# A change to a kernel

A Trainium2 kernel in raw Bass. Each change is traced through the code before it is run; then its result is given, and at the end why.

## The inputs

From the reference program:

~~~python
D_MODEL = 1024
BATCH = 1
SEQ = 256
DEPTH = 1
D_MIX = D_MODEL
ATTN_WIDTH = D_MIX // 2
N_DIFF_HEADS = 4
DIFF_HEAD_DIM = ATTN_WIDTH // (2 * N_DIFF_HEADS)
DIFF_V_DIM = 2 * DIFF_HEAD_DIM
ATTN_QK = N_DIFF_HEADS * 2 * DIFF_HEAD_DIM
POOL_WIDTH = D_MIX - ATTN_WIDTH
POOL_WINDOWS = (2, 4, 8, 16)
N_POOL_GROUPS = len(POOL_WINDOWS)
POOL_GROUP_DIM = POOL_WIDTH // N_POOL_GROUPS
D_IN_PROJ = 2 * ATTN_QK + ATTN_WIDTH + POOL_WIDTH
ROPE_THETA = 500000.0
ROPE_DIM = DIFF_HEAD_DIM // 4
Q_BLOCK = 128
N_EXPERTS = 32
TOP_K = 4
D_EXPERT = D_MODEL
SWIGLU_LIMIT = 7.0
SWIGLU_ALPHA = 1.702
MOE_BLOCK = 128
PLE_DIM = 256
EPS = 1e-6
N_Q_HEADS = 8
N_KV_HEADS = 2
GROUP = N_Q_HEADS // N_KV_HEADS
HEAD_DIM = 64
ROT_DIM = HEAD_DIM // 4
WINDOW = 128
ATTN_BLOCK = 128
ATTN_WIDTH_2 = N_Q_HEADS * HEAD_DIM
KV_WIDTH = N_KV_HEADS * HEAD_DIM
HGRN_HEADS = 4
HGRN_KEY_DIM = 128
HGRN_VAL_DIM = 128
HGRN_KEY_WIDTH = HGRN_HEADS * HGRN_KEY_DIM
HGRN_WIDTH = HGRN_HEADS * HGRN_VAL_DIM
def setup_inputs(seed=0):
    out = dict(first_inputs(seed))
    for name, value in second_inputs(seed + 1).items():
        if name != "x":
            out[name + "_2"] = value
    return out
def setup_inputs(seed=0):
    import zlib
    import numpy as np
    out = dict(_drawn_inputs(seed))
    spreads = {}
    factors = {'lam_k2': 5.372,
     'b_gate': 3.732,
     'b_up': 8.0,
     'b_down': 6.212,
     'ple_gate_norm': 6.747,
     'ple_post_norm': 5.24,
     'norm1_w_2': 4.134,
     'q_norm_w_2': 8.0,
     'k_norm_w_2': 7.299,
     'attn_sinks_2': 200.0,
     'hgrn_lower_bounds_2': 2.836,
     'hgrn_norm_w_2': 20.326,
     'b_router_group_2': 64.0,
     'b_router_expert_2': 64.0,
     'norm2_w_2': 8.0,
     'w_router_group_2': 3.638,
     'w_router_expert_2': 3.527,
     'w_gate_experts_2': 3.305,
     'w_up_experts_2': 3.115,
     'w_down_experts_2': 3.111}
    for name, (base, spread) in spreads.items():
        noise = np.random.default_rng([zlib.crc32(name.encode()), seed]).standard_normal(out[name].shape)
        drawn = base * np.exp(spread * noise) if base else spread * noise
        out[name] = __import__('jax').numpy.asarray(drawn.astype(out[name].dtype))
    for name, factor in factors.items():
        out[name] = (out[name] * factor).astype(out[name].dtype)
    return out
~~~

## The kernel

This version passes the check below. Parts that the changes do not touch are left out, as marked.

~~~python
import math
from contextlib import ExitStack
import numpy as np
import concourse.bass as bass
from concourse import mybir
from concourse.bass import ds
F32 = mybir.dt.float32
I32 = mybir.dt.int32
BF16 = mybir.dt.bfloat16
ALU = mybir.AluOpType
ACT = mybir.ActivationFunctionType
X = mybir.AxisListType.X
P = 128
T = 256
TT = T // P
D = 1024
DC = D // P
EPS = 1e-6
NEG = -1.0e30
E = 32
CAP, CAP2 = 64, 32
CAPS = (CAP, CAP2)
ROUNDS = (T // CAP, T // CAP2)
# ... lines 24 to 35 left out
def two_blocks(nc, w, out):
    ctx = ExitStack()
    sems = {}
    def sem(name):
        if name not in sems:
            sems[name] = ctx.enter_context(nc.semaphore(name))
        return sems[name]
    def sb(name, shape, dt=F32):
        return ctx.enter_context(nc.sbuf_tensor(name, shape, dt))
    with ctx:
        ring = sb("ring", [P, SLOTS, SLOT])
        h = sb("h", [P, TT, D])
        xs = sb("xs", [P, TT, D])
        xT = sb("xT", [P, DC, T])
        Z = sb("Z", [P, TT, 4864])
# ... lines 51 to 59 left out
        iota = sb("iota", [P, CAP])
# ... lines 61 to 84 left out
        def bank(k):
            return ps[:, k, :]
# ... lines 87 to 92 left out
        sc0 = scr[:, 4096:5120].rearrange("p (g k) -> p g k", k=P)
        tmp = scr[:, 5120:6144]
        wT = scr[:, 6144:7680].rearrange("p (g q) -> p g q", q=P)
        poolT = scr[:, 7680:8704].rearrange("p (g t) -> p g t", t=T)
        poolM = Z[:, 0, 2048:4096].rearrange("p (s g t) -> p s g t", s=2, g=4)
# ... lines 98 to 104 stand in the diff
        wrt = moe[:, 0:256].rearrange("p (c e) -> p c e", c=DC)
        wrt2 = scr[:, 5120:5632].rearrange("p (c e) -> p c e", c=DC)
        part = scr[:, 2048:2304]
        STRIPS = (4, 2)
        hT = xs[:, :, :].rearrange("p a n -> p (a n)").rearrange("p (c t) -> p c t", t=T)
        squares_out = scr[:, 6400:8448].rearrange("p (a n) -> p a n", a=TT)
        TURN_BANKS = ((2, 3, 6, 7), (0, 1, 2, 3))
        logit = moe[:, 288:360].rearrange("p (a e) -> p a e", a=TT)
        msk, gat, eqs, pre = (moe[:, 360 + 64 * k:424 + 64 * k].rearrange("p (a e) -> p a e", a=TT) for k in range(4))
        rank = moe[:, 616:1128].rearrange("p (a r) -> p a r", a=TT)
        top = moe[:, 1128:1144].rearrange("p (a k) -> p a k", a=TT)
        few = moe[:, 1144:1256]
        one_hot = moe[:, 1256:1384].rearrange("p (a s) -> p a s", a=TT)
        gated = moe[:, 1384:1640].rearrange("p (a n) -> p a n", a=TT)
        back = moe[:, 1640:1896]
# ... lines 120 to 126 stand in the diff
        x_picked, x_hid, x_g, x_t, x_h, x_back = (spare[:, 256 * k:256 * (k + 1)] for k in range(6))
# ... lines 128 to 134 stand in the diff
            src = w[name][0].rearrange("(p c) n -> p c n", p=P)
            return src[:, :, lo:lo + n], src.shape[1], n
        PARTS = (K, Q, U, V)
        PART_LO = {Q: 0, K: 512, V: 1024, U: 1536}
        front = [cols("w_in", PART_LO[part], 512) for part in PARTS]
# ... lines 140 to 143 left out
        def chunks(name, lo, n):
            return w[name][0].rearrange("(c p) n -> p c n", p=P)[:, :, lo:lo + n], DC, n
        middle = [(chunks("w_ple_gate", 0, 512), 3), (chunks("w_ple_gate", 512, 512), 4),
                  (chunks(W2, 0, 512), 6), (chunks(W2, 512, 256), 8), (chunks(W2, 768, 512), 10),
                  (chunks(W2, 1280, 512), 12), (chunks(W2, 1792, 512), 14), (chunks(W2, 2304, 512), 16),
                  (chunks(W2, 2816, 512), 18), (chunks(W2, 3328, 512), 20), (chunks(W2, 3840, 512), 22),
                  (chunks(W2, 4352, 512), 24), (cols("w_branch_attn_2", 0, 1024), 28),
# ... lines 151 to 156 left out
        HC = (4, 2)
# ... lines 158 to 163 left out
        def expert_loads(k, e, s0):
            def src(name, text, **sizes):
                return w[name][0, ds(e, 1)].rearrange(text, p=P, **sizes)
            if k == 0:
                loads = []
                for i, name in enumerate((GATES[0], UPS[0])):
                    for q in range(2):
                        v = src(name, "a (p c) n -> p (a c n)")
                        loads.append((s0 + 2 * i + q, ring[:, s0 + 2 * i + q, :], v[:, SLOT * q:SLOT * (q + 1)]))
                v = src(DOWNS[0], "a (j p c) n -> p j (a c n)", j=2)
# ... lines 174 to 177 left out
            for i, name in enumerate((GATES[1], UPS[1])):
                loads.append((s0 + i, ring[:, s0 + i, :], src(name, "a (p c) n -> p (a c n)")))
            loads.append((s0 + 2, ring[:, s0 + 2, :], src(DOWNS[1], "a (p j) n -> p (a j n)")))
            return loads
        LOADS = ((1,) * 6, (1,) * 3)
        LAST = ({"gate": 1, "up": 3, "down": 5}, {"gate_up": 1, "down": 2})
        PAIR = (1, 2)
        NEXT = (["one_hot", "one_hot", "bias", "picked"], ["one_hot", "one_hot", "picked"])
        OWN = (["gated", "gated", "gate_min", "clip", "prod", "hidden", "hid"], ["gated", "gated", "prod", "hidden"])
        AHEAD = ("one_hot", "picked", "rows", "gathered", "turned")
        STEPS = {"act": ["rows", "sigmoid", "back", "hid", "y"], "pe": ["gathered", "turned", "back", "hid", "scattered"]}
# ... lines 189 to 220 left out
        hq, fg = Z[:, 0, 3840:4864], Z[:, 1, 3840:4864]
# ... lines 222 to 226 left out
        g_sig = [Z[:, a, 3328:3840] for a in range(TT)]
# ... lines 228 to 238 left out
        def _(sp):
# ... lines 240 to 242 left out
            for s, (src, c, n) in enumerate(front):
                per = c // FRONT_PIECES[s]
                for part in range(FRONT_PIECES[s]):
                    r = slice(part * per, (part + 1) * per)
                    sp.dma_start(slot(s, c, n)[:, r, :], src[:, r, :]).then_inc(sem("first_half") if s == part == 0 else full[s], 16)
# ... lines 248 to 254 left out
            for k, name in enumerate(("ffn_norm", "norm2_w_2", "ple_gate_norm", "norm1_w_2")):
                late(gchunk[:, k, :], w[name][0].rearrange("(c p) -> p c", p=P))
            for k, name in enumerate(("q_norm_w_2", "k_norm_w_2")):
# ... lines 258 to 266 left out
            def experts(k, first):
                for u in range(PAIR[k]):
                    for s, dst, src in expert_loads(k, E - 1 if k == 0 else u, PER[k] * u):
                        first(s)
                        sp.dma_start(dst, src).then_inc(full[s], 16)
                if k == 0:
                    for s, dst, src in expert_loads(0, E - 2, 0):
                        sp.wait_ge(free[s], 1)
                        sp.dma_start(dst, src).then_inc(full[s], 16)
                    sp.wait_ge(sem("list"), 1)
                with sp.Fori(2 if k == 0 else 1, E // PAIR[k]) as n:
                    for u in range(PAIR[k]):
                        e = sp.value_load(lst[0:1, ds(n + ORDER, 1)], min_val=0, max_val=E - 1) if k == 0 else n * PAIR[k] + u
                        for s, dst, src in expert_loads(k, e, PER[k] * u):
                            sp.wait_ge(free[s], n + FREE0[k][s])
                            sp.dma_start(dst, src).then_inc(full[s], 16)
                sp.wait_ge(sem("list"), k + 1)
                n = sp.value_load(lst[0:1, 0:1], min_val=0, max_val=NLIST)
                with sp.If(n > 0):
                    with sp.Fori(0, n) as i:
                        e = sp.value_load(lst[0:1, ds(i + 1, 1)], min_val=0, max_val=E - 1)
                        seen = [0] * SLOTS
                        for s, dst, src in expert_loads(k, e, 0):
# ... lines 290 to 293 left out
                            sp.dma_start(dst, src).then_inc(sem(f"over_full{k}_{s}"), 16)
# ... lines 295 to 297 left out
            for i, ((src, c, n), _) in enumerate(middle):
# ... lines 299 to 303 left out
                sp.dma_start(slot(s, c, n), src).then_inc(full[s], 16)
# ... lines 305 to 311 left out
        def _(pool):
            done = [0]
            def step(ins):
                ins.then_inc(sem("pool_chain"), 1)
                done[0] += 1
                pool.wait_ge(sem("pool_chain"), done[0])
# ... lines 318 to 334 left out
            step(pool.iota(iota[:, :], pattern=[[1, CAP]], base=0, channel_multiplier=0,
# ... lines 336 to 338 left out
            for k in range(ROUNDS[0] - 1):
                pool.memset(thr[:, k:k + 1], float(CAP * (k + 1)))
            for k in range(ROUNDS[1] - 1):
                pool.memset(thr[:, ROUNDS[0] - 1 + k:ROUNDS[0] + k], float(CAP2 * (k + 1)))
            for g, win in enumerate((2, 4, 8, 16)):
# ... lines 344 to 350 left out
            for s in range(2):
                v = poolM[:, s, :, s * P:(s + 1) * P]
                step(pool.tensor_tensor(v, v, ident[:, None, :].broadcast_to([P, 4, P]), ALU.subtract))
            pool.wait_ge(sem("ident"), 1)
            step(pool.tensor_tensor(sel[:, 0:E], ident[:, 0:E], ident[:, E:2 * E], ALU.add))
            for r in (2, 3):
                step(pool.tensor_tensor(sel[:, 0:E], sel[:, 0:E], ident[:, r * E:(r + 1) * E], ALU.add))
            step(pool.memset(sel[:, E:E + 1], 0.0))
# ... lines 359 to 371 stand in the diff
            step(pool.memset(pair[:, :, :], 1.0))
            for level in range(LEVELS - 1):
                n = 2 ** level
                v = pair[:, level, :].rearrange("p (b j) -> p b j", j=n)
                select(v, ALU.is_ge, 0.0, 0, [[-2 * n, P // 2 // n], [0, n]], 1)
                select(v, ALU.is_ge, 0.0, n - 1, [[2 * n, P // 2 // n], [0, n]], -1)
            pool.memset(st[:, 153:154], 0.0).then_inc(sem("consts"), 1)
            pool.wait_ge(sem("mixed"), 4)
            step(pool.memset(wrt2, 0.0))
            for dst, src in ((wrt2[:, :, 0:4], w["w_router_group_2"][0].rearrange("(c p) e -> p c e", p=P)),
                             (wrt2[:, :, 4:36], w["w_router_expert_2"][0].rearrange("(c p) e -> p c e", p=P))):
                pool.dma_start(dst, src).then_inc(sem("router_loaded"), 16)
        @block.scalar
        def _(act):
            def load(dst, src, name="small_loaded"):
                act.dma_start(dst, src, allow_slow_non_contiguous=src.shape[-1] * src.ap[-1][0] != src.shape[-1]).then_inc(sem(name), 16)
# ... lines 388 to 395 left out
            for k, name in enumerate(("positions", "positions_2")):
                load(posi[:, 2 * k:2 * k + 2], w[name][0].rearrange("(a p) -> p a", p=P), "pos_loaded")
            n_small = [0]
            def small(dst, src):
                n_small[0] += 1
                load(dst, src)
            for k, name in enumerate(("q_norm", "k_norm")):
                small(qkw[:, k, :], w[name][0].partition_broadcast(P))
            for k, name in enumerate(("lam_q1", "lam_k1", "lam_q2", "lam_k2")):
# ... lines 405 to 409 left out
            def leave_z(j):
                part, a = PARTS[j // 2], j % 2
                act.wait_ge(sem("proj"), j + 1)
                act.wait_ge(sem("rstd"), 1)
                if part in (Q, K):
                    act.activation(sq[:, a, 512 * part:512 * (part + 1)], bank(j % 2), ACT.Square, scale=rstd[:, a:a + 1])\
                        .then_inc(sem("squares"), 1)
                lo = PART_LO[part]
                act.activation(Z[:, a, lo:lo + 512], bank(j % 2), ACT.Identity, scale=rstd[:, a:a + 1]).then_inc(sem("z_copied"), 1)
# ... lines 419 to 430 left out
            for a in range(TT):
                act.wait_ge(sem("qk_turned"), 2 * a + 1)
                act.copy(qkT[:, 0:4, a * P:(a + 1) * P],
                         bank(4 + 2 * a).rearrange("p (g t) -> p g t", g=4)).then_inc(sem("q_copied"), 1)
            act.wait_ge(sem("pooled"), 1)
# ... lines 436 to 440 left out
            for g in range(8):
                act.activation(sc0[:, g, :], sc0[:, g, :], ACT.Exp, bias=qss[:, g:g + 1],
# ... lines 443 to 445 left out
            for g in range(8):
                act.activation(sc1[:, g, :], sc1[:, g, :], ACT.Exp, bias=qss[:, 8 + g:9 + g],
# ... lines 448 to 459 left out
            def experts(k, ready):
                norm((F_NORM, N2_NORM)[k], ready)
                act.wait_ge(sem("partial"), k + 1)
                act.copy(part, bank(4)[:, 0:T]).then_inc(sem("partial_copied"), 1)
                if k == 1:
                    act.wait_ge(sem("group_max"), 1)
                    for a in range(TT):
                        act.activation(few[:, 100 + 4 * a:104 + 4 * a], logit[:, a, 0:4], ACT.Exp, bias=few[:, 8 + a:9 + a],
                                       accum_out=few[:, 12 + a:13 + a]).then_inc(sem("group_exp"), 1)
                act.wait_ge(sem("top"), k + 1)
                for a in range(TT):
                    act.activation(gat[:, a, :], logit[:, a, NR[k] - E:NR[k]], ACT.Exp, bias=few[:, a:a + 1])\
# ... lines 472 to 482 left out
                def leave_back(q, p):
                    after(act, k, q, "pe", "back", p)
                    act.copy(back, bank(7)[:, 0:T]).then_inc(done_by(q, "act", "back"), 1)
                def leave_hid(q, p):
                    after(act, k, q, "pe", "hid", p)
                    lo, n = ((T, T), (0, P))[k]
                    act.copy(hid[:, lo:lo + n], bank(7)[:, T:T + n]).then_inc(done_by(q, "act", "hid"), 1)
# ... lines 490 to 497 left out
                if k == 0:
# ... lines 499 to 517 left out
                    act.wait_ge(sem("x_pe"), X_PE["gathered"])
# ... lines 519 to 524 left out
                    act.wait_ge(sem("x_pe"), X_PE["hid"])
                    act.copy(x_hid, bank(6)[:, 0:256]).then_inc(sem("x_act"), 1)
                    act.wait_ge(sem("x_pe"), X_PE["down"])
# ... lines 528 to 601 left out
            for a in range(TT):
                act.activation(g_sig[a], Z[:, a, 1280:1792], ACT.Sigmoid).then_inc(sem("g_sig"), 1)
# ... lines 604 to 625 left out
        def _(dve):
            done = [0]
            def step(ins):
                ins.then_inc(sem("dve_chain"), 1)
                done[0] += 1
                dve.wait_ge(sem("dve_chain"), done[0])
            tt, ts, stt = dve.tensor_tensor, dve.tensor_scalar, dve.scalar_tensor_tensor
            def norm(k):
                dve.wait_ge(sem("norm_sumsq"), 2 * (k + 1))
                ts(ms, ss, 1.0 / D, EPS, ALU.mult, ALU.add).then_inc(sem("mean_sq"), 1)
# ... lines 636 to 670 left out
            ts(ms, ss, 1.0 / D, EPS, ALU.mult, ALU.add).then_inc(sem("mean_sq"), 1)
            dve.wait_ge(sem("root"), NORM_NTH[A_NORM])
            dve.reciprocal(rstd, rt).then_inc(sem("rstd"), 1)
            dve.wait_ge(sem("consts"), 1)
# ... lines 675 to 695 left out
            heads = Z[:, :, 0:1024].rearrange("p a (k g d) -> p a k g d", k=2, d=64)
            sums_qk, means_qk, inv_qk = (v.rearrange("p (k a g) -> p k a g", k=2, a=TT) for v in (qss, qms, qrs))
            for nth, part in zip(QK_NTH, (K, Q)):
                dve.wait_ge(sem("squares"), 2 * (nth - 1))
                step(dve.tensor_reduce(sums_qk[:, part], sq[:, :, 512 * part:512 * (part + 1)].rearrange("p a (g d) -> p a g d", d=64), X, ALU.add))
                ts(means_qk[:, part], sums_qk[:, part], 1.0 / 64, EPS, ALU.mult, ALU.add).then_inc(sem("mean_sq"), 1)
                dve.wait_ge(sem("root"), nth)
                step(dve.reciprocal(qrs[:, 16 * part:16 * part + 16], qrt[:, 16 * part:16 * part + 16]))
                dve.wait_ge(sem("z_copied"), 2 * (nth - 1))
                v = heads[:, :, part]
                step(tt(v, v, inv_qk[:, part, :, :, None].broadcast_to([P, TT, 8, 64]), ALU.mult))
                step(tt(v, v, qkw[:, part, None, None, :].broadcast_to([P, TT, 8, 64]), ALU.mult))
                if part == K:
# ... lines 709 to 714 left out
            for a in range(TT):
                dve.wait_ge(sem("qk_turned"), 2 * a + 2)
# ... lines 717 to 735 left out
            step(tt(lam[:, 4:5], lam[:, 3:4], lam[:, 2:3], ALU.subtract))
# ... lines 737 to 774 left out
            def experts(k):
# ... lines 776 to 781 left out
                residual(k, 3)
                leave_turned(k, 2)
                leave_turned(k, 3)
                dve.wait_ge(sem("norm_sumsq"), 2 * ((F_NORM, N2_NORM)[k] + 1))
                ts(ms, ss, 1.0 / D, EPS, ALU.mult, ALU.add).then_inc(sem("mean_sq"), 1)
# ... lines 787 to 793 stand in the diff
                step(ins)
                lg = logit[:, :, off:off + E]
                if k == 1:
                    grp = logit[:, :, 0:4]
                    step(dve.tensor_reduce(few[:, 4:6], grp, X, ALU.max))
# ... lines 799 to 807 left out
                    step(ts(msk[:, :, 0:4], msk[:, :, 0:4], 1.0, -NEG, ALU.subtract, ALU.mult))
# ... lines 809 to 844 left out
                def choose_bias(q, e):
                    if k == 0:
                        dve.tensor_copy(pick_bias, sel[:, ds(e, 1)].broadcast_to([P, CAP])).then_inc(done_by(q, "dve", "bias"), 1)
                def gather(q, p):
                    after(dve, k, q, "pe", "turned", p)
# ... lines 850 to 855 left out
                def gate(q, p, e, r):
# ... lines 857 to 860 left out
                def activate(q, p, n, s0, ready=None):
                    ready = ready or (lambda name: stage(dve, k, q, n, s0, name))
                    if k == 0:
                        ready("gate")
                        ts(act_g, bank(4), 7.0, None, ALU.min).then_inc(done_by(q, "dve", "gate_min"), 1)
                        ready("up")
# ... lines 867 to 880 left out
                def leave(q, p):
                    if k == 0:
                        after(dve, k, q, "pe", "hid", p)
                        dve.tensor_copy(hid[:, 0:T], bank(5)[:, 0:T]).then_inc(done_by(q, "dve", "hid"), 1)
# ... lines 885 to 944 left out
                if k == 0:
# ... lines 946 to 956 left out
                    def chained_with_extra(p):
# ... lines 958 to 966 left out
                        dve.wait_ge(sem("x_pe"), X_PE["turned"])
# ... lines 968 to 973 left out
                        activate(q, p, p, 0, lambda name: dve.wait_ge(sem("x_pe"), X_PE[name]))
# ... lines 975 to 991 left out
                        dve.wait_ge(sem("x_pe"), X_PE["back"])
# ... lines 993 to 998 left out
                    ts(qms[:, 0:2], qss[:, 0:2], 1.0 / D, EPS, ALU.mult, ALU.add).then_inc(sem("mean_sq"), 1)
# ... lines 1000 to 1053 left out
            def token_scale(k):
                dve.wait_ge(sem("norm_sumsq"), 2 * (k + 1))
                ts(ms, ss, 1.0 / D, EPS, ALU.mult, ALU.add).then_inc(sem("mean_sq"), 1)
# ... lines 1057 to 1067 left out
            tt(lb[:, 2, :], lbc[:, 0, :], lbc[:, 1, :], ALU.subtract).then_inc(sem("lb_diff"), 1)
# ... lines 1069 to 1086 left out
            qk2 = Z[:, :, 0:640].rearrange("p a (g d) -> p a g d", d=64)
# ... lines 1088 to 1107 left out
            for k in range(3):
                dve.wait_ge(sem("qk_turned"), 4 + k + 1)
# ... lines 1110 to 1137 left out
            for a, sc in enumerate((sA0, sA1)):
# ... lines 1139 to 1141 left out
                step(tt(qrt[:, 8 * a:8 * a + 8], sinks[:, :], m, ALU.subtract))
# ... lines 1143 to 1173 left out
                   ident[:, None, :].broadcast_to([P, 4, P]), ALU.mult).then_inc(sem("chosen_A"), 1)
            dve.wait_ge(sem("g_sig"), 2)
            for a in range(TT):
                v = Z[:, a, 1280:1792]
# ... lines 1178 to 1184 stand in the diff
            copy_p(range(2))
            for k in range(3, 5):
                level(k)
            copy_p(range(2, 6))
# ... lines 1189 to 1198 left out
            for a in range(TT):
                dve.wait_ge(sem("branch_turned"), a + 1)
                dve.tensor_copy(Z[:, a, 0:512], bank(4 + a)).then_inc(sem("branch_copied"), 1)
# ... lines 1202 to 1212 left out
            for a in range(TT):
                v = o2[:, 512 * a:512 * (a + 1)]
                tt(v, v, Z[:, a, 1280:1792], ALU.mult).then_inc(sem("branch_ready"), 1)
            for b in range(4):
                a, n = b // 2, b % 2
                dve.wait_ge(sem("dense2"), 25 + b)
                r = slice(512 * n, 512 * (n + 1))
                tt(xs[:, a, r], bank(b), Z[:, a, 1792 + 512 * n:2304 + 512 * n], ALU.mult).then_inc(sem("branch_a"), 1)
            for a in range(TT):
                dve.wait_ge(sem("branch_turned"), a + 3)
                dve.tensor_copy(Z[:, a, 768:1280], bank(4 + a)).then_inc(sem("branch_copied"), 1)
            dve.wait_ge(sem("branch_a"), 4)
            for b in range(4):
                a, n = b // 2, b % 2
                dve.wait_ge(sem("dense2"), 29 + b)
                r = slice(512 * n, 512 * (n + 1))
                t = scr[:, 2048 + 512 * b:2560 + 512 * b]
                step(tt(t, bank((6, 7, 4, 5)[b]), Z[:, a, 2816 + 512 * n:3328 + 512 * n], ALU.mult))
# ... lines 1231 to 1237 left out
        def _(pe):
            def turn(dst, src, c, stride, n, who):
                for i in range(n):
                    last = pe.transpose(dst[:, i * P:(i + 1) * P], src[:, c + i:c + i + stride * (P - 1) + 1:stride], ident[:, :])
# ... lines 1242 to 1261 left out
            for k in range(4):
                for i in range(4):
                    lo = 512 * (k % 2) + P * i
                    last = pe.transpose(bank(4 + k)[:, i * P:(i + 1) * P], Z[:, k // 2, lo:lo + P], ident[:, :])
                last.then_inc(sem("qk_turned"), 1)
            pe.wait_ge(sem("z_copied"), 6)
            pe.wait_ge(sem("consts"), 1)
            pe.wait_ge(sem("small_loaded"), 16 * N_SMALL)
            for g in range(4):
                for s in range(2):
                    last = pe.matmul(bank(2 + g // 2)[:, (g % 2) * T:(g % 2 + 1) * T],
                                     Z[:, s, 1536 + g * P:1536 + (g + 1) * P], poolM[:, s, g, :],
                                     start=s == 0, stop=s == 1)
            last.then_inc(sem("pooled"), 1)
            pe.wait_ge(sem("q_copied"), 2)
            pe.wait_ge(sem("k_copied"), 2)
            for i in range(4):
                for c in range(2):
                    r = slice(64 * c, 64 * c + 64)
# ... lines 1281 to 1284 left out
            for hp in range(2):
                if hp == 1:
                    pe.wait_ge(sem("pool_copied"), 2)
                for i in range(2):
                    for c in range(2):
                        r = slice(64 * c, 64 * c + 64)
# ... lines 1291 to 1302 left out
            def turn_w(k, a, kt, b):
                pe.wait_ge(sem("w_ready"), a + 1)
                for i in range(4):
                    src = (sc0, sc1)[a][:, i, kt * P:(kt + 1) * P]
                    last = pe.transpose(bank(b)[:, i * P:(i + 1) * P], src, ident[:, :])
                last.then_inc(sem("w_turned"), 1)
            def turn_chunks(dst, src):
                for i in range(4):
                    last = pe.transpose(dst[:, i * P:(i + 1) * P], src[:, i * P:(i + 1) * P], ident[:, :])
# ... lines 1312 to 1331 left out
            for a in range(TT):
                for i in range(4):
                    for kt in range(a + 1):
                        last = pe.matmul(bank(2 + a)[:, i * P:(i + 1) * P], wT[:, 4 * (a + kt) + i, :],
                                         Z[:, kt, 1024 + i * P:1024 + (i + 1) * P], start=kt == 0, stop=kt == a)
# ... lines 1337 to 1348 left out
            for b in range(4):
                if b == 0:
                    pe.wait_ge(sem("mix_copied_dve"), 1)
                elif b == 1:
                    pe.wait_ge(sem("mix_copied_act"), 3)
                out_half(b, 0).then_inc(sem("out1"), 1)
                if b >= 1:
# ... lines 1356 to 1362 stand in the diff
                    for c in range(4 * n, 4 * n + 4):
                        s = c % STRIPS[k]
                        last = pe.matmul(bank(4)[width * s:width * (s + 1), 0:T], wr[:, c, :], hT[:, c, :],
                                         start=c < STRIPS[k], stop=c >= DC - STRIPS[k], skip_group_check=True)
                last.then_inc(sem("partial"), 1)
                pe.wait_ge(sem("partial_copied"), k + 1)
                for a in range(TT):
                    last = pe.matmul(bank(6)[:, NR[k] * a:NR[k] * (a + 1)], part[:, a * P:(a + 1) * P],
# ... lines 1371 to 1389 left out
                def gather_rows(q, p):
                    after(pe, k, q, "dve", "one_hot", p)
                    n, c = CAPS[k], (4, 2)[k]
                    for a in range(TT):
                        for j in range(DC // c):
                            last = pe.matmul(bank(6)[n * j:n * (j + 1), 0:P * c].rearrange("p (q c) -> p q c", c=c), one_hot[:, a, 0:n],
                                             h[:, a, :].rearrange("p (q c) -> p q c", c=DC)[:, :, c * j:c * (j + 1)],
                                             start=a == 0, stop=a == TT - 1, skip_group_check=True)
                    last.then_inc(done_by(q, "pe", "gathered"), 1)
                def turn_rows(q, p):
# ... lines 1400 to 1402 left out
                        last = pe.transpose(bank(6)[:, c * P:(c + 1) * P], rows[k][:, c:n * P:n], ident[:, :])
                    last.then_inc(done_by(q, "pe", "turned"), 1)
                def halves(dst, lhsT, rhs, start):
                    for j in range(2):
# ... lines 1407 to 1419 stand in the diff
                    for c in range(4):
                        last = halves(bank(4 + s // 2), picked[:, (2 * c + s % 2) * CAP:(2 * c + s % 2 + 1) * CAP],
                                      lambda j: v[:, c, 512 * j:512 * (j + 1)], False)
                    return last
                def gate_up(q, p, s0, filled, freed):
                    if k == 0:
                        gate_up_bias(q, p)
                        for s in range(4):
                            gate_up_slot(s, s0, filled).then_inc(freed(s), 1)
                        return
                    after(pe, k, q, "dve", "picked", p)
                    for s in range(2):
                        filled(s)
                        v = slot(s0 + s, DC, 512)
                        for c in range(DC):
                            chunk = 4 * (c % 2) + c // 2
                            for t in range(4):
                                last = pe.matmul(bank(4)[CAP2 * t:CAP2 * (t + 1), P * s:P * (s + 1)],
                                                 picked[:, chunk * CAP2:(chunk + 1) * CAP2], v[:, c, t:512:4],
                                                 start=c == 0, stop=True, skip_group_check=True)
                        last.then_inc(freed(s), 1)
                def back_turn(q, p):
# ... lines 1442 to 1444 left out
                    last.then_inc(done_by(q, "pe", "back"), 1)
                def hid_turn(q, p):
                    after(pe, k, q, "dve", "hidden", p)
                    for c in range(HC[0] if k == 0 else 0):
                        dst = bank(5)[:, c * P:(c + 1) * P] if c < HC[k] - 2 else bank(7)[:, T + c % 2 * P:T + (c % 2 + 1) * P]
                        last = pe.transpose(dst, act_h[:, c:FF[k] // 2:HC[k]], ident[:, :])
                    if k == 1:
                        last = pe.transpose(bank(7)[:, T:T + P], act_h[:, 0:P], ident[:, :])
                    last.then_inc(done_by(q, "pe", "hid"), 1)
                def down(q, p, s0, filled, freed):
                    after(pe, k, q, "act", "hid", p)
                    if k == 1:
                        filled(2)
                        v = slot(s0 + 2, 4, 1024)
                        for j in range(4):
                            for t in range(4):
                                last = pe.matmul(bank(5)[CAP2 * t:CAP2 * (t + 1), 0:T], hid[:, CAP2 * j:CAP2 * (j + 1)],
                                                 v[:, j, T * t:T * (t + 1)], start=j == 0, stop=True, skip_group_check=True)
                        last.then_inc(freed(2), 1)
                        return
                    after(pe, k, q, "dve", "hid", p)
                    for g in range(2):
                        down_slot(g, s0, filled).then_inc(freed(4 + g), 1)
                def down_slot(g, s0, filled):
                    filled(4 + g)
                    v = slot(s0 + 4 + g, 4, 1024)
                    for c in range(HC[0]):
                        last = halves(bank(7), hid[:, c * P + CAP * g:c * P + CAP * (g + 1)],
                                      lambda j: v[:, c, 512 * j:512 * (j + 1)], g == 0 and c == 0)
                    return last
                def scatter(q, p):
                    after(pe, k, q, "act", "back", p)
                    after(pe, k, q, "act", "y", p)
                    if k == 0:
                        for a in range(TT):
                            for j in range(2):
                                last = pe.matmul(bank(2 * a + j), back[CAP * j:CAP * (j + 1), a * P:(a + 1) * P],
                                                 y[CAP * j:CAP * (j + 1), :], start=False, stop=True, skip_group_check=True)
                    else:
                        for i in range(2 * 4):
                            t, a = i % 4, i // 4
                            r = slice(CAP2 * t, CAP2 * (t + 1))
                            last = pe.matmul(bank(t)[:, 256 * a:256 * (a + 1)], back[r, a * P:(a + 1) * P],
                                             y[r, 0:T], start=False, stop=True, skip_group_check=True)
                    last.then_inc(done_by(q, "pe", "scattered"), 1)
                def rest(q, p, s0, filled, freed):
                    after(pe, k, q, "act", "back", p)
                    hid_turn(q, p)
                    down(q, p, s0, filled, freed)
                    scatter(q, p)
                def main(n, s0):
                    def filled(s):
                        pe.wait_ge(full[s0 + s], 16 * LOADS[k][s] * (n + 1) + 16 * FULL0[k][s0 + s])
                    return s0, filled, lambda s: free[s0 + s]
# ... lines 1499 to 1517 left out
                if k == 0:
                    def chained(p, prev):
                        gate_up(q, p, *main(p, 0))
                        if prev is not None:
                            scatter(q, prev)
                        back_turn(q, p)
                        gather_rows(q, p + 1)
                        after(pe, k, q, "act", "back", p)
# ... lines 1526 to 1549 stand in the diff
                        for a in range(TT):
                            for j in range(4):
                                last = pe.matmul(bank(6)[32 * j:32 * (j + 1), 0:256].rearrange("p (q c) -> p q c", c=2),
                                                 one_hot[:, a, 0:32], h[:, a, :].rearrange("p (q c) -> p q c", c=DC)[:, :, 2 * j:2 * (j + 1)],
                                                 start=a == 0, stop=a == TT - 1, skip_group_check=True)
                        last.then_inc(sem("x_pe"), 1)
                        gate_up_bias(q, p)
                        gate_up_slot(0, 0, filled)
                        pe.wait_ge(sem("x_act"), X_ACT["rows"])
                        for c in range(2):
                            last = pe.transpose(bank(6)[:, c * P:(c + 1) * P], rows[0][:, c:256:2], ident[:, :])
# ... lines 1561 to 1578 stand in the diff
                        hid_turn(q, p)
                        after(pe, k, q, "act", "hid", p)
                        after(pe, k, q, "dve", "hid", p)
                        down_slot(0, 0, filled)
                        pe.wait_ge(sem("x_dve"), X_DVE["hidden"])
                        for j in range(2):
                            last = pe.transpose(bank(6)[:, j * P:(j + 1) * P], x_h[:, j * P:(j + 1) * P], ident[:, :])
                        last.then_inc(sem("x_pe"), 1)
                        down_slot(1, 0, filled).then_inc(sem("x_pe"), 1)
                        pe.wait_ge(sem("x_act"), X_ACT["hid"])
# ... lines 1589 to 1592 left out
                        last.then_inc(sem("x_pe"), 1)
                        for g in range(2):
                            v = slot(4 + g, 4, 1024)
                            for c in range(4):
                                for t in range(4):
                                    last = pe.matmul(bank(5)[32 * t:32 * (t + 1), 0:256], x_hid[:, g * P + 32 * c:g * P + 32 * (c + 1)],
                                                     v[:, c, 256 * t:256 * (t + 1)], start=g == 0 and c == 0, stop=True, skip_group_check=True)
                            last.then_inc(freed(4 + g), 1)
# ... lines 1601 to 1605 left out
                        for a in range(TT):
                            for j in range(2):
                                pe.matmul(bank(2 * a + j), x_back[64 * j:64 * j + 32, a * P:(a + 1) * P], x_y[64 * j:64 * j + 32, :],
                                          start=False, stop=True, skip_group_check=True)
                        back_turn(q, p + 1)
                        gather_rows(q, p + 2)
                        after(pe, k, q, "act", "back", p + 1)
                        hid_turn(q, p + 1)
                        turn_rows(q, p + 2)
                        down(q, p + 1, *main(p + 1, 0))
# ... lines 1616 to 1618 left out
                    for a in range(TT):
                        for j in range(2):
                            pe.matmul(bank(2 * a + j), gates_T[:, a * P:(a + 1) * P], bias_dn[:, 512 * j:512 * (j + 1)],
                                      start=False, stop=True, skip_group_check=True)
# ... lines 1623 to 1645 left out
                else:
                    def overlapped(p, n, s0, prev=None):
                        gate_up(q, p, *main(n, s0))
                        gather_rows(q, p + 1)
                        if prev:
                            down(q, prev[0], *main(*prev[1:]))
                        turn_rows(q, p + 1)
                        if prev:
                            after(pe, k, q, "act", "back", prev[0])
# ... lines 1655 to 1657 left out
                        after(pe, k, q, "act", "hid", p)
# ... lines 1659 to 1664 left out
                    down(q, E - 1, *main(E // 2 - 1, 3))
# ... lines 1666 to 1669 left out
                with pe.If(n > 0):
                    with pe.Fori(0, n) as p:
                        def filled(s):
                            pe.wait_ge(sem(f"over_full{k}_{s}"), 16 * LOADS[k][s] * (p + 1))
                        def freed(s):
                            return sem(f"over_free{k}_{s}")
                        gather_rows(q, p)
                        turn_rows(q, p)
                        gate_up(q, p, 0, filled, freed)
                        back_turn(q, p)
                        rest(q, p, 0, filled, freed)
# ... lines 1681 to 1747 left out
            for a in range(TT):
                for i in range(4):
                    last = pe.transpose(bank(4 + a)[:, i * P:(i + 1) * P], Z[:, a, i * P:(i + 1) * P], ident[:, :])
                last.then_inc(sem("qk_turned"), 1)
            for a in range(TT):
                last = pe.transpose(bank(6)[:, a * P:(a + 1) * P], Z[:, a, 512:640], ident[:, :])
            last.then_inc(sem("qk_turned"), 1)
# ... lines 1755 to 1800 left out
            def turn_p(ks):
                for k in ks:
# ... lines 1803 to 1809 left out
                    for i in range(4):
                        src = sA0[:, g0 + i, :] if k < 2 else sA1[:, g0 + i, (k // 2 - 1) * P:(k // 2) * P]
# ... lines 1812 to 1907 left out
~~~

## The check

Each version is built for the chip and then run in the instruction-level simulator with its race detector on. The run must end, and the outputs must be finite and agree with the reference within bounds. A version can fail by a data race, a semaphore race, a deadlock, NaN or inf, wrong values, a read of memory that it has not written, or a refusal by the build. The simulator fills memory that was never written with NaN and refuses most reads of bytes that still belong to an earlier tile.

## Change 1, to the kernel above

~~~diff
--- before.py
+++ after.py
@@ -98,7 +98,8 @@
         wpool = Z[:, 1, 2048:2560].rearrange("p (g d) -> p g d", g=4)
         pscale = Z[:, 1, 2560:3072]
         post = Z[:, 1, 3840:4864]
-        bias_gu = Z[:, 0, 0:512]
+        bias_gu = Z[:, 0, 0:1024].bitcast(BF16)
+        bias_rest = Z[:, 0, 2048:4096]
         bias_dn = Z[0:E, 0, 2048:3072]
         act_g, act_t, act_h = (Z[:, 0, 3072 + 512 * k:3584 + 512 * k] for k in range(3))
         moe = Z[:, 1, :]
@@ -120,7 +121,7 @@
         picked = moe[:, 1896:2408]
         hid = moe[:, 2408:2920]
         y = moe[:, 2920:3432]
-        pick_bias = moe[:, 3432:3432 + CAP]
+        pick_bias = moe[:, 3432:3432 + CAP // 2].bitcast(BF16)
         gates_T = moe[0:E, 3496:3496 + T]
         rows = (scr[:, 1024:1536], moe[:, 3432:3688])
         spare = xs[:, :, :].rearrange("p a n -> p (a n)")
@@ -128,7 +129,7 @@
         x_y = spare[:, 1536:2048]
         order_row = spare[0:1, 0:224].rearrange("p (k n) -> p k n", n=56)
         ORDER, RANK_OF_EXTRA, NO_RANK = 34, 68, ROUNDS[0] * E
-        X_PE = {name: n + 1 for n, name in enumerate(("gathered", "turned", "gate", "bias0", "bias1", "bias2", "up", "hid", "down", "back"))}
+        X_PE = {name: n + 1 for n, name in enumerate(("gathered", "turned", "gate", "up", "hid", "down", "back"))}
         X_DVE = {name: n + 1 for n, name in enumerate(("one_hot", "picked", "min", "clip", "prod", "hidden", "gated"))}
         X_ACT = {name: n + 1 for n, name in enumerate(("rows", "sigmoid", "hid", "y"))}
         def cols(name, lo, n):
@@ -359,13 +360,23 @@
             step(pool.tensor_tensor(sel2[:, :], ident[:, 0:36], ident[:, 64:100], ALU.add))
             step(pool.memset(st[:, 150:152], 0.0))
             pool.memset(st[:, 152:153], 0.0).then_inc(sem("consts"), 1)
+            pool.wait_ge(sem("qk_turned"), 4)
+            pool.wait_ge(sem("pooled"), 1)
+            for part in range(3):
+                for i, name in enumerate(("b_gate", "b_up")):
+                    pool.dma_start(bias_rest[E * part:E * (part + 1), D * i:D * (i + 1)], w[name][0]).then_inc(sem("router_loaded"), 16)
+            pool.memset(bias_gu[3 * E:4 * E, :], 0.0)
+            pool.wait_ge(sem("router_loaded"), 16 * 6)
+            for part in range(3):
+                rows96 = slice(0, E * (3 - part))
+                last = pool.tensor_copy(bias_gu[rows96, :], bias_rest[rows96, :])
+                if part < 2:
+                    step(last)
+                    rows96 = slice(0, E * (2 - part))
+                    step(pool.tensor_tensor(bias_rest[rows96, :], bias_rest[rows96, :], bias_gu[rows96, :], ALU.subtract))
+            last.then_inc(sem("consts"), 1)
             pool.wait_ge(sem("mix_ready"), 4)
-            for dst, src in ((wrt, w["w_router"][0].rearrange("(c p) e -> p c e", p=P)),
-                             (bias_gu[0:E, :], w["b_gate"][0][:, 0:512]),
-                             (bias_gu[E:2 * E, :], w["b_gate"][0][:, 512:1024]),
-                             (bias_gu[2 * E:3 * E, :], w["b_up"][0][:, 0:512]),
-                             (bias_gu[3 * E:4 * E, :], w["b_up"][0][:, 512:1024]),
-                             (bias_dn, w["b_down"][0])):
+            for dst, src in ((wrt, w["w_router"][0].rearrange("(c p) e -> p c e", p=P)), (bias_dn, w["b_down"][0])):
                 pool.dma_start(dst, src).then_inc(sem("router_loaded"), 16)
             pool.dma_start(p_tok, w["p"][0, 0].rearrange("(a p) n -> p a n", p=P)).then_inc(sem("p_loaded"), 16)
             pool.dma_start(w_p, w["w_ple_proj"][0].rearrange("(p c) n -> p c n", p=P)).then_inc(sem("p_loaded"), 16)
@@ -787,7 +798,7 @@
                 dve.wait_ge(sem("root"), NORM_NTH[(F_NORM, N2_NORM)[k]])
                 step(dve.reciprocal(rstd, rt))
                 dve.wait_ge(sem("logits"), k + 1)
-                dve.wait_ge(sem("router_loaded"), 16 * (6, 8)[k])
+                dve.wait_ge(sem("router_loaded"), 16 * (8, 10)[k])
                 for a in range(TT):
                     ins = stt(out=logit[:, a, 0:NR[k]], in0=bank(6)[:, NR[k] * a:NR[k] * (a + 1)], scalar=rstd[:, a:a + 1],
                               in1=(brt, brt2)[k][:, 0:NR[k]], op0=ALU.mult, op1=ALU.add)
@@ -1178,7 +1189,7 @@
                 step(tt(v, v, g_sig[a], ALU.mult))
                 v = v.rearrange("p (g d) -> p g d", d=P)
                 tt(v, v, hnorm[:, None, :].broadcast_to([P, 4, P]), ALU.mult).then_inc(sem("g_silu"), 1)
-            dve.wait_ge(sem("consts"), 2)
+            dve.wait_ge(sem("consts"), 3)
             dve.wait_ge(sem("chosen_A"), 2)
             for k in range(3):
                 level(k)
@@ -1356,7 +1367,7 @@
                     turn_h(0, b - 1)
             def experts(k):
                 turn_h(k, 3)
-                pe.wait_ge(sem("router_loaded"), 16 * (6, 8)[k])
+                pe.wait_ge(sem("router_loaded"), 16 * (8, 10)[k])
                 wr, width = (wrt, wrt2)[k], P // STRIPS[k]
                 for n in range(2):
                     pe.wait_ge(sem("norm_xT"), 4 * (F_NORM, N2_NORM)[k] + 2 * n + 2)
@@ -1407,13 +1418,13 @@
                         last = pe.matmul(dst[CAP * j:CAP * (j + 1)], lhsT, rhs(j), start=start, stop=True,
                                          skip_group_check=True)
                     return last
+                if k == 0:
+                    pe.wait_ge(sem("consts"), 2)
                 def gate_up_bias(q, p):
                     after(pe, k, q, "dve", "picked", p)
                     after(pe, k, q, "dve", "bias", p)
-                    for r in range(4):
-                        rows32 = slice(E * r, E * (r + 1))
-                        pe.matmul(bank(4 + r // 2)[CAP * (r % 2):CAP * (r % 2 + 1)], pick_bias[rows32, :], bias_gu[rows32, :],
-                                  start=True, stop=True, skip_group_check=True)
+                    for i in range(2):
+                        halves(bank(4 + i), pick_bias[:, :], lambda j: bias_gu[:, D * i + 512 * j:D * i + 512 * (j + 1)], True)
                 def gate_up_slot(s, s0, filled):
                     filled(s)
                     v = slot(s0 + s, 4, 1024)
@@ -1526,24 +1537,19 @@
                         hid_turn(q, p)
                         turn_rows(q, p + 1)
                         down(q, p, *main(p, 0))
-                    def x_gate_up(s, chunks=range(4)):
+                    def x_gate_up(s):
                         v, out = slot(s, 4, 1024), 256 * (s // 2)
-                        for c in chunks:
+                        for c in range(4):
                             cc = 4 * (s % 2) + c
                             chunk = 4 * (cc % 2) + cc // 2
                             for t in range(4):
                                 last = pe.matmul(bank(6)[32 * t:32 * (t + 1), out:out + 256], x_picked[:, 32 * chunk:32 * (chunk + 1)],
-                                                 v[:, c, t:1024:4], start=cc == 0, stop=True, skip_group_check=True)
+                                                 v[:, c, t:1024:4], start=False, stop=True, skip_group_check=True)
                         return last
-                    def x_bias(r):
-                        if r:
-                            pe.wait_ge(sem("x_pe"), X_PE[f"bias{r - 1}"])
-                        rows32 = slice(E * r, E * (r + 1))
+                    def x_bias(i):
                         for t in range(4):
-                            last = pe.matmul(bank(6)[32 * t:32 * (t + 1), P * r:P * (r + 1)], pick_bias[rows32, 0:32],
-                                             bias_gu[rows32, t:512:4], start=False, stop=True, skip_group_check=True)
-                        if r < 3:
-                            last.then_inc(sem("x_pe"), 1)
+                            pe.matmul(bank(6)[32 * t:32 * (t + 1), 256 * i:256 * (i + 1)], pick_bias[:, 0:32],
+                                      bias_gu[:, D * i + t:D * (i + 1):4], start=True, stop=True, skip_group_check=True)
                     def chained_with_extra(p):
                         _, filled, freed = main(p, 0)
                         pe.wait_ge(sem("x_dve"), X_DVE["one_hot"])
@@ -1561,18 +1567,14 @@
                         last.then_inc(sem("x_pe"), 1)
                         gate_up_slot(1, 0, filled).then_inc(sem("x_pe"), 1)
                         pe.wait_ge(sem("x_dve"), X_DVE["picked"])
+                        x_bias(0)
                         x_gate_up(0).then_inc(freed(0), 1)
-                        x_bias(0)
-                        x_gate_up(1, range(2))
+                        x_gate_up(1).then_inc(freed(1), 1)
+                        gate_up_slot(2, 0, filled)
                         x_bias(1)
-                        x_gate_up(1, range(2, 4)).then_inc(freed(1), 1)
-                        gate_up_slot(2, 0, filled)
                         x_gate_up(2).then_inc(freed(2), 1)
-                        x_bias(2)
                         gate_up_slot(3, 0, filled).then_inc(sem("x_pe"), 1)
-                        x_gate_up(3, range(2))
-                        x_bias(3)
-                        x_gate_up(3, range(2, 4)).then_inc(freed(3), 1)
+                        x_gate_up(3).then_inc(freed(3), 1)
                         scatter(q, p - 1)
                         back_turn(q, p)
                         after(pe, k, q, "act", "back", p)
~~~

### Trace

1. Hunks in order.
 - Views: `bias_gu` becomes bf16 [128, 2048] over Z[:, 0, 0:1024]. `bias_rest` is new, fp32 over Z[:, 0, 2048:4096].
 - `pick_bias` becomes 64 bf16 in moe[:, 3432:3464].
 - `X_PE` drops three names, so it has seven.
 - Pool: waits on `qk_turned` and `pooled`, six bias DMAs, a memset, the split loop, a `consts` increment; then the loop after `mix_ready` loads only `wrt` and `bias_dn`.
 - DVE and PE `router_loaded` counts go from (6, 8) to (8, 10).
 - DVE `consts` wait goes from 2 to 3.
 - PE: new `consts` wait of 2, and `gate_up_bias` uses full-height matmuls into banks 4 and 5.
 - Extra round: `x_gate_up` and `x_bias` change their start flags and order in bank 6.

2. View sizes. 1024 fp32 columns bitcast to 2048 bf16, which is 2*D. `bias_rest` has 2048 fp32 columns, also 2*D. `pick_bias` has 32 words, which is 64 bf16, equal to CAP. It ends at 3464, before `gates_T` at 3496. All fit.

3. Can the early bias DMAs overwrite live data? `bias_rest` is exactly `poolM`. The pooling matmuls read `poolM[:, s, g, :]` and the last increments `pooled`; Pool waits for it. `bias_gu` covers the Q and K columns of Z tile 0. The loop `for k in range(4)` transposes Z[:, k // 2, lo:lo + P] with lo from 0 to 896 and increments `qk_turned` four times; Pool waits for 4. DVE's in-place normalisation precedes those transposes. The printed readers are closed. Any other reader of the old data in these columns between that point and the experts is in left-out lines.

4. Split loop by hand.
 - Part 0: rows 0:96 copied to bf16, stepped; rest[0:64] minus gu[0:64], stepped.
 - Part 1: rows 0:64 copied, stepped; rest[0:32] minus gu[0:32], stepped.
 - Part 2: rows 0:32 copied, not stepped.
 - Rows 64:96 hold the high part, 32:64 the middle, 0:32 the low, 96:128 zero.
 - `sel[:, e]` is the sum of four identity blocks, one on each row p with p % 32 == e. The product therefore adds high, middle and low, plus zero. Three bf16 parts keep nearly all of fp32, and the picker is exactly 0 or 1. Column E is zero and adds no bias. Values are right.

5. Operands of these instructions. Everything is SBUF on Pool, which is allowed. Starts are partition 0 or 96. The copy casts fp32 to bf16; the subtraction writes fp32. The memset of rows 96:128 is disjoint from the copies, and later stepped Pool work follows it before `consts` reaches 2. Nothing illegal appears.

6. Semaphore counts. `router_loaded` reaches 96 after the six bias DMAs, and Pool's wait `16 * 6` precedes further issues. `wrt` and `bias_dn` bring 128, the (8) wait; the two `wrt2` loads bring 160, the (10) wait. `consts` is 1 at st[:, 152:153], 2 at the last copy, 3 at st[:, 153:154]; waits are 1, 2 and 3. Pool waits on PE work that needs only `consts` 1, already given, so no cycle forms.

7. Is `bias_gu` complete when PE reads it? `pe.wait_ge(sem("consts"), 2)` stands ahead of every `gate_up_bias` for k == 0, and its increment is on the final copy. That also orders the later DVE write of `act_g` and ScalarE write of `act_t`, which overlap `bias_rest`, because activation follows PE's gate work. Closed.

8. Main bias matmuls. `halves(bank(4 + i), ..., True)` puts [64, 512] at partitions 64j with rhs columns D*i + 512*j. Formerly r = 2*i + j held the same bias half at the same place. Each half clears its own two quadrants, and the slot matmuls follow with start False. Both operands are bf16. K is now 128, so the earlier row tiles within one bank disappear.

9. Extra round, bank 6. `x_bias(0)` starts columns 0:256 of each quadrant t with `bias_gu[:, t:1024:4]`, 256 elements. `x_gate_up(0)` and `(1)` add to it. `x_bias(1)` then starts columns 256:512. The Trainium skill (PSUM page) says a starting matmul clears bits over the whole bank and quadrant, not data. Does that lose gate sums? No: gate accumulation has ended, and `x_gate_up(2)` and `(3)` touch only 256:512, whose bits `x_bias(1)` set.

10. `x_pe` counts. Gathered 1, turned 2, gate from `gate_up_slot(1)` 3, up from `gate_up_slot(3)` 4, hid transposes 5, `down_slot(1)` 6, back 7. The three removed self-increments match the three removed names. The removed self-waits separated row tiles that no longer exist. `pick_bias` is last read earlier than before.

11. What follows the unstepped final copy? Its operands are `bias_gu[0:32]` and `bias_rest[0:32]`, the latter being Z[0:32, 0, 2048:4096]. The next Pool lines are `last.then_inc(sem("consts"), 1)`, `pool.wait_ge(sem("mix_ready"), 4)`, then `pool.dma_start` for `wrt` and for `bias_dn`. `bias_dn` is Z[0:32, 0, 2048:3072]: the DMA writes the very bytes that the copy reads.

12. Does something order those two? Pool never waits on `consts` 2, nor on `pool_chain` for this copy. The only PE wait on `consts` 2 lies in the experts, after the mix phase, so nothing printed makes `mix_ready` depend on it; the `mix_ready` increments are left out. The Trainium skill (PSUM page) says the sequencer waits only for earlier instructions to be dispatched, not completed; DMA engines run apart. Elsewhere `step(pool.memset(wrt2, 0.0))` waits before a DMA onto the same bytes. Here no such wait exists. If `mix_ready` is already 4, the DMA may start during the copy.

13. Arithmetic, counts and PSUM flags close. The one access left open is the `bias_dn` write against the last split copy's read of `bias_rest[0:32]`. It would be met as a write-after-read race, unless the detector counts Pool queue order as ordering a DMA after a compute instruction. A data race is the forecast, held with moderate confidence.

Verdict before the run: it fails with a data race (chance of passing: 45 in 100).

### Result

The version failed with a data race.

~~~text
RaceCondition: Single-core race (core 0)
WRITE(Z) without proper synchronization with prior op READ(Z) which is Pool instruction #95, but this WRITE is only synchronized with Pool instructions through #94. The current op is SDMA packets on SWDGE queue 0 (qPoolDynamic) engines 0,1,2,3,4,5,6,7,8,9,10,11,12,13,14,15 (#7 on engine 0).
Prior Instruction I-489 :  PL TensorCopy wait:S[pool_chain]>=37 out=[dt.bfloat16@Z_set:[[19456, 32], [1, 2048]]] in=[dt.float32@Z_set+2048:[[9728, 32], [1, 2048]]]  update:S[consts]++1
Current Instruction I-492 :  PL DMACopy out=[dt.float32@Z_set+2048:[[9728, 32], [1, 1024]]] in=[dt.float32@in_b_down_set:[[1024, 32], [1, 1024]]] queue=qPoolDynamic mode=Copy oob_is_err=True cce_op=AluOpType.bypass single_packet=False ant_dge_precooked=False  update:S[router_loaded]+=16
  F
~~~

## Trying a fix

Steps 11 to 13 found this fault. The prior read, Pool #95 (I-489), is the unstepped copy of `bias_rest[0:32]`; I-492 is the `bias_dn` load, synchronized only through #94. A Pool wait on the copy's own `consts` increment, the second, supplies the missing order.

~~~diff
--- before.py
+++ after.py
@@ -376,4 +376,5 @@
                     step(pool.tensor_tensor(bias_rest[rows96, :], bias_rest[rows96, :], bias_gu[rows96, :], ALU.subtract))
             last.then_inc(sem("consts"), 1)
+            pool.wait_ge(sem("consts"), 2)
             pool.wait_ge(sem("mix_ready"), 4)
             for dst, src in ((wrt, w["w_router"][0].rearrange("(c p) e -> p c e", p=P)), (bias_dn, w["b_down"][0])):
~~~

Both increments that make `consts` 2 come from earlier Pool instructions, so the wait can end and the `bias_dn` DMA is issued only after the copy has completed. No count changes, and the third increment follows later on Pool. The remaining risk is a fault that the race hid: an unprinted user of Z columns 0:1024 or 2048:4096, or the reordered bank 6 work of the extra round, which had not yet been reached. Chance of passing: 83 in 100.

The patched version passed the check.

The run confirms that the added wait removes the reported race and that no second fault that the check can find was hidden behind it; the patched version was not run on a chip. The patch cures the fault and keeps the whole change. It gives up only the freedom of Pool to go on past the last copy before that copy completes. The wait could equally stand after the one on `mix_ready`, just ahead of the loads.

## Why change 1 failed

The deciding rule is borne out by the message: a DMA issued on Pool's queue is not ordered after an earlier Pool compute instruction by queue order alone; a wait, direct or through a chain of waits, or an explicit drain of Pool has to cover that instruction's completion. Before the change `bias_rest` did not exist and the biases were loaded straight into `bias_gu`, so no Pool compute instruction read these bytes shortly before the `bias_dn` load.

Whether the hazard is real on a chip is not settled here: the Trainium skill (GPSIMD page) says completion gates only what waits on the instruction's semaphore, and the bytes move on separate DMA engines. The overwritten columns hold what is left of `b_gate`, so low parts of the gate bias would be wrong wherever the load lands before the copy has read them; those of `b_up` lie in 3072:4096, outside the load. Whether the wait on `mix_ready` usually hides it was not tested.

The trace in hindsight. The forecast was right. Steps 11 and 12 decided it and hold. The result settles the doubts of steps 12 and 13: the left-out `mix_ready` increments do not order the pair, and Pool queue order does not count. Step 3 left other users of the Z columns to left-out lines; the patched version shows no race there in the simulator.

To carry over. When a staging buffer shares bytes with a later DMA destination, check that the DMA is issued only after every earlier compute read of the shared bytes has completed, by a wait of the issuing engine that covers them directly or through a chain of waits, or, for that engine's own compute, by an explicit drain. A loop's final trip that skips the chained wait deserves a special look.
